# A change to a kernel

A Trainium2 kernel in raw Bass. Each change is traced through the code before it is run; then its result is given, and at the end why.

## The inputs

From the reference program:

~~~python
D_MODEL = 1024
BATCH = 1
SEQ = 1024
DEPTH = 1
DEC_BATCH = 8
DEC_SEQ = 4
PAST_LEN = 512
PAGE_SIZE = 128
MIX_WIDTH = D_MODEL
GDN_WIDTH = MIX_WIDTH // 2
GDN_HEADS = 4
GDN_DK = GDN_WIDTH // GDN_HEADS
GDN_DV = GDN_WIDTH // GDN_HEADS
GDN_CONV = 4
GDN_CHUNK = 64
DIFF_WIDTH = MIX_WIDTH - GDN_WIDTH
DIFF_HEADS = 4
DIFF_DV = DIFF_WIDTH // DIFF_HEADS
DIFF_DQK = DIFF_DV // 2
Q_BLOCK = 128
D_FF = 2816
FFN_CONV = 3
EPS = 1e-6
COL_GDN_Z = 3 * GDN_WIDTH
COL_GDN_B = 4 * GDN_WIDTH
COL_GDN_A = COL_GDN_B + GDN_HEADS
COL_DIFF = COL_GDN_A + GDN_HEADS
IN_COLS = COL_DIFF + 3 * DIFF_WIDTH
kernel_name = 'hybrid_gdn_diffattn_step'
~~~

The reference program's inputs, by name, type and shape:

~~~text
x_prompt: float32 [1, 1024, 1024]
x_sample: float32 [8, 4, 1024]
state_gdn_conv: float32 [1, 8, 3, 1536]
state_gdn_S: float32 [1, 8, 4, 128, 128]
cache_k: float32 [1, 40, 128, 4, 128]
cache_v: float32 [1, 40, 128, 4, 128]
page_table: int32 [8, 4]
state_ffn_conv: float32 [1, 8, 2, 5632]
attn_norm_g: float32 [1, 1024]
w_in: float32 [1, 1024, 3592]
gdn_conv_w: float32 [1, 4, 1536]
gdn_A_log: float32 [1, 4]
gdn_dt_bias: float32 [1, 4]
gdn_out_norm_g: float32 [1, 128]
diff_q_norm_g: float32 [1, 64]
diff_k_norm_g: float32 [1, 64]
diff_lambda_q1: float32 [1, 64]
diff_lambda_k1: float32 [1, 64]
diff_lambda_q2: float32 [1, 64]
diff_lambda_k2: float32 [1, 64]
diff_subln_g: float32 [1, 128]
w_out: float32 [1, 1024, 1024]
ffn_norm_g: float32 [1, 1024]
w_up: float32 [1, 1024, 5632]
ffn_conv_w: float32 [1, 3, 5632]
ffn_conv_b: float32 [1, 5632]
w_down: float32 [1, 2816, 1024]
~~~

## The kernel

This version passes the check below. Parts that the changes do not touch are left out, as marked.

~~~python
import math
from contextlib import ExitStack
import concourse.bass as bass
from concourse import mybir
F32 = mybir.dt.float32
F32R = mybir.dt.float32r
BF16 = mybir.dt.bfloat16
I32 = mybir.dt.int32
ALU = mybir.AluOpType
ACT = mybir.ActivationFunctionType
AX = mybir.AxisListType
P = 128
D = 1024
KT = D // P
SEQ = 1024
NB = 8
NL = 4
NS = NB * NL
T = SEQ + NS
NG = 3
TG = T // NG
H = 4
# ... lines 23 to 61 left out
        at = (self.top + 31) // 32 * 32
# ... lines 63 to 73 left out
def hybrid_step(nc, i, o):
# ... lines 75 to 90 left out
    c = {
# ... lines 92 to 94 left out
        "gain": keep.sb("gain", [P, 4]),
# ... lines 96 to 141 left out
def norm_and_projection(nc, i, o, c, feat, ba, x_hi, x_lo, x_scratch, z_scratch, z_out, sem):
# ... lines 143 to 179 left out
    psum = [m.ps(f"proj{s}", [P, NG, 512]) for s in range(2)]
# ... lines 181 to 183 left out
    NJ = 4 * H * NG
# ... lines 185 to 189 left out
    squared, rooted, inverted, diag_made = (sem(f"x_{n}") for n in ("squared", "rooted", "inverted", "diag_made"))
# ... lines 191 to 205 left out
    sq_made, sq_hi_made, sq_lo_made, sq_summed, sq_rooted, root_inverted, normed = (
        sem(f"h_{x}") for x in ("sq_made", "sq_hi_made", "sq_lo_made", "sq_summed", "sq_rooted", "root_inverted", "normed"))
# ... lines 208 to 222 left out
    def job(j):
        x, h, g = j // (H * NG), j // NG % H, j % NG
        if x == 0:
            return h, g, DH ** -0.5, 0
        if x == 1:
            return 4 * H + h, g, c["gain"][:, 3:4], 1
        if x == 2:
            return H + h, g, 1.0, 0
        return 3 * H + h, g, c["gain"][:, 2:3], 1
    def jobs_in(n, g):
        k = NG * (n - K0 - 2) + g
# ... lines 234 to 238 left out
    def pieces_in(n, g):
        k = NG * (n - Q0) + g
# ... lines 241 to 245 left out
    slots = [(n, g) for n in range(K0, NTILE) for g in range(NG)]
    uses = [use for at in slots for use in [("job", j) for j in jobs_in(*at)] + [("rows", p) for p in pieces_in(*at)]]
# ... lines 248 to 251 left out
    def bank_is_free(pe, kind, x):
# ... lines 253 to 255 left out
        elif uses[u][0] == "job":
# ... lines 257 to 272 left out
    with nc.Block() as block:
        @block.sync
        def _(sp):
# ... lines 276 to 311 left out
            for n in range(K0, NTILE):
# ... lines 313 to 319 left out
                if n >= Q0 + 2:
                    for g in range(NG):
                        for p in pieces_in(n - 2, g):
                            store_rows(sp, p)
            for n in (NTILE - 2, NTILE - 1):
                for g in range(NG):
# ... lines 326 to 333 left out
        def _(pool):
# ... lines 335 to 364 left out
            def square(j):
# ... lines 366 to 368 left out
                elif t < 4 * H:
# ... lines 370 to 391 left out
        def _(act):
# ... lines 393 to 397 left out
            def root_of(t):
# ... lines 399 to 403 left out
                nc.scalar.activation(rms[0:n, t:t + 1], square_sum[0:n, t:t + 1], ACT.Sqrt, bias=c["eps"][0:n, 0:1], scale=1.0
                                     ).then_inc(rooted, 1)
# ... lines 406 to 471 left out
            def square_root(j):
                _, _, _, e = job(j)
                act.wait_ge(sq_summed, j + 1)
                if j >= 2:
                    act.wait_ge(normed, j - 1)
# ... lines 477 to 493 left out
            for n in range(K0, NTILE):
                s = n % 2
                if n == K0:
                    for g in range(NG):
# ... lines 498 to 501 left out
                if n < V0 or Q0 <= n < Z0:
# ... lines 503 to 507 left out
                    nc.scalar.copy(feat[:, t, :].rearrange("p (g t) -> p g t", g=NG), psum[s][:, :, 0:TG]).then_inc(evacuated, 1)
                elif n < Q0:
# ... lines 510 to 512 left out
                    nc.scalar.copy(buf[:, n - V0, 0:T].rearrange("p (g t) -> p g t", g=NG), psum[s][:, :, 0:TG]).then_inc(evacuated, 1)
                else:
# ... lines 515 to 518 left out
                    nc.scalar.copy(acc[s][:, 0:T].rearrange("p (g t) -> p g t", g=NG), psum[s][:, :, 0:TG]).then_inc(evacuated, 1)
# ... lines 520 to 531 left out
        def _(dve):
# ... lines 533 to 539 left out
            def inverse(t):
                n = rows_of(t)
                dve.wait_ge(rooted, t + 1)
# ... lines 543 to 563 left out
            for j, scale in enumerate((DH ** 0.5, (1.0 - LAM_INIT) * DH ** 0.5, 1.0, HALF ** 0.5)):
                nc.vector.tensor_scalar(c["gain"][:, j:j + 1], psum[0][:, 0, 2 * KT + j:2 * KT + j + 1], scale, None,
# ... lines 566 to 633 left out
            def head_scale(j):
                t, g, gain, _ = job(j)
# ... lines 636 to 639 left out
                nc.vector.scalar_tensor_tensor(out=x, in0=x, scalar=gain, in1=root[j % 2][:, :], op0=ALU.mult, op1=ALU.mult
                                               ).then_inc(normed, 1)
# ... lines 642 to 663 left out
        def _(pe):
# ... lines 665 to 722 left out
            def tile(n, s):
                pe.wait_ge(split_lo, done(n))
                pe.wait_ge(evacuated, done(n - 2))
                for g in range(NG):
# ... lines 727 to 739 left out
            def turn_gates():
                pe.wait_ge(ba_kept, NG)
# ... lines 742 to 766 left out
            def turn_rows(p):
# ... lines 768 to 771 left out
                if p == NT + 1:
                    pe.wait_ge(normed, 2 * H * NG)
# ... lines 774 to 778 left out
            for n in range(K0, NTILE):
# ... lines 780 to 782 left out
                for g in range(NG):
                    mm = project_group(nc, psum[s][:, g, 0:TG], g, w_hi[s], w_lo[s], x_hi, x_lo)
                    if g == NG - 1:
# ... lines 786 to 797 left out
def chunk_masks(nc, m, sem, n, name):
# ... lines 799 to 801 left out
    def emit(pool):
        blocks = n // NL if n == NS else 1
        width = n // blocks
# ... lines 805 to 808 left out
        for t, fill in ((up, 0.0), (far, NEG)):
            v = t[:, :].rearrange("p (b l) -> p b l", b=blocks)
            pool.affine_select(out=v, in_=v, compare_op=ALU.is_ge, fill=fill, base=0, pattern=[[width, blocks], [1, width]],
                               channel_multiplier=-1).then_inc(ready, 1)
            k += 1
            if blocks > 1:
                pool.wait_ge(ready, k)
                pool.affine_select(out=v, in_=v, compare_op=ALU.is_ge, fill=fill, base=0,
                                   pattern=[[-width, blocks], [0, width]], channel_multiplier=1).then_inc(ready, 1)
# ... lines 818 to 843 left out
def delta_and_attention(nc, i, o, c, feat, ba, key_in, at_scratch, dd_scratch, z_out, S_out, sem):
# ... lines 845 to 853 left out
    S = pair_of("c_S", W4)
# ... lines 855 to 874 left out
    score = [m.ps(f"a_score{x}", [P, SEQ]) for x in range(2)]
# ... lines 876 to 935 left out
    def cols(h, b, at=0):
# ... lines 937 to 955 left out
    with nc.Block() as block:
# ... lines 957 to 1049 left out
        def _(pe):
# ... lines 1051 to 1093 left out
            def turn_keys(n):
                if n == 0:
                    pe.wait_ge(KE_ready, 1)
                elif n == 1:
# ... lines 1098 to 1199 left out
            def scores(a):
# ... lines 1201 to 1206 left out
                for k0 in range(0, n - P, 512):
                    k1 = min(n - P, k0 + 512)
                    for x in range(2):
                        nc.tensor.matmul(score[x][:, k0:k1], q[x], feat[half[x], 4 * H + h, k0:k1], start=True, stop=True)
                for x in range(2):
                    nc.tensor.matmul(score[x][:, n - P:n], q[x], feat[half[x], 4 * H + h, n - P:n], start=True, stop=False)
                for x in range(2):
                    nc.tensor.matmul(score[x][:, n - P:n], ident16[:, :], far16[:, :], start=False, stop=True).then_inc(scored, 1)
# ... lines 1215 to 1291 left out
        def _(act):
# ... lines 1293 to 1304 left out
            def exps(a, x):
                n = (units[a][1] + 1) * P
                act.wait_ge(maxed, 2 * a + x + 1)
                nc.scalar.activation(e[a % NE][x][:, 0:n], score[x][:, 0:n], ACT.Exp, bias=nmax[:, a % NE, x:x + 1],
# ... lines 1309 to 1370 left out
        def _(dve):
# ... lines 1372 to 1437 left out
            def maxima(a):
                n = (units[a][1] + 1) * P
                dve.wait_ge(scored, 2 * a + 2)
                for x in range(2):
                    nc.vector.tensor_reduce(out=nmax[:, a % NE, x:x + 1], in_=score[x][:, 0:n], axis=AX.X, op=ALU.max,
# ... lines 1443 to 1492 left out
def sample_stage(nc, i, o, c, feat, ba, key_in, z_scratch, S_out, o_hi, o_lo, sem):
# ... lines 1494 to 1522 left out
    NBT = 2
# ... lines 1524 to 1528 left out
    keyT = [over_split.sb("p_keyT0", [P, H, PAST]), m_low.sb("p_keyT1", [P, H, PAST])]
    val_wide = [m_low.sb(f"p_val{b}", [P, NPG, GW]) for b in range(4, NV)]
    v_new = m_low.sb("p_v_new", [NS, GW])
    QS = NR + RW
    q_pad = [m_low.sb(f"p_q{t}", [P, H * SB * QS]) for t in range(NBT)]
    q_few = [m.sb(f"p_q_few{t}", [P, H * SB * RW]) for t in range(NBT)]
    zero16 = m.sb("p_zero16", [P, P], BF16)
    e = [m.sb(f"p_e{t}", [P, PAST + NS]) for t in range(NBT)]
    fresh = [m.sb(f"p_fresh{t}", [P, NS]) for t in range(NBT)]
    mapT = m_low.sb("p_mapT", [P, NPG, P])
    mapT_new = m.sb("p_mapTn", [NS, P])
    out_rows = [e[t][:, 0:GW] for t in range(NBT)]
    stat = [m.sb(f"p_stat{t}", [P, 8]) for t in range(NBT)]
    maskT = over_raw.sb("p_maskT", [NS, NBT, P])
    mask_few = mapT[0:NS, 0, 0:NBT * NR].rearrange("p (t r) -> p t r", t=NBT)
    mask = m.sb("p_mask", [P, NBT, NS])
    sign_row = m.sb("p_sign_row", [1, P])
    sign = m.sb("p_sign", [P, 1])
    NH = 2 * H
    SET = 4
    sq = [late.sb(f"o_sq{x}", [P, TG]) for x in range(2)] + [e[x][:, 0:TG] for x in range(2)]
    sq_few = [sq[t][:, 0:H * SB * NL].rearrange("p (h n) -> p h n", h=H) for t in range(NBT)]
    o_junk = sq[0][:, 0:DH]
    roots_few = [m.sb(f"o_roots_few{t}", [P, H, SB * NL]) for t in range(NBT)]
    strip = late.sb("o_strip", [P, NS + 1])
    spread_r = late.sb("o_spread_r", [P, NH, P], F32R)
    o_eps = m.sb("o_eps", [P, 1])
    z_few = late.sb("o_z_few", [P, H, NS])
    roots = late.sb("o_roots", [P, TG])
    roots_hi = [late.sb(f"o_roots_hi{x}", [P, TG], F32R) for x in range(2)]
    roots_lo = [late.sb(f"o_roots_lo{x}", [P, TG], F32R) for x in range(2)]
    head_out = [feat[:, t if t < H else 2 * H + t, :] for t in range(NH)]
    zT = feat[:, 4 * H:5 * H, 0:SEQ]
    GROUPS = [slice(0, TG), slice(TG, 2 * TG), slice(2 * TG, SEQ), slice(SEQ, T)]
    bank_a, bank_b = m.ps("s_bank_a", [P, 512]), m.ps("s_bank_b", [P, 512])
    key_ps = [m.ps(f"p_key_ps{x}", [P, 512]) for x in range(2)]
    score = [m.ps(f"p_score{t}", [P, 512]) for t in range(NBT)]
    fresh_ps = [m.ps(f"p_fresh_ps{t}", [P, 512]) for t in range(NBT)]
    state_in, state_out = sem("s_state_in"), sem("s_state_out")
    masks_ready, rows_ready, zero_made, pe_done = (sem(f"s_{n}") for n in ("masks_ready", "rows_ready", "zero_made", "pe_done"))
    act_done, dve_done, q_rows_put, decayed = (sem(f"s_{n}") for n in ("act_done", "dve_done", "q_rows_put", "decayed"))
    PE = {n: k + 1 for k, n in enumerate("first kv_turned A AA DT w vn qS o S0 S1 S2 S3 S4 S5 S6 S7 o_turned".split())}
    SC = {n: k + 1 for k, n in enumerate("gb e_row eg ET w o_sq o o_root".split())}
    DV = {n: k + 1 for k, n in enumerate(
        "fold w_zero q_zero far own arg dec KE AT PT nbeg kbg kdec vb I_AT A I_AA DT vn spread0 spread1 "
        "S0 S1 S2 S3 S4 S5 S6 S7 o_inverse o_scaled".split())}
    k_in, vn_in = [sem(f"p_k_in{s}") for s in range(NK)], sem("p_vn_in")
    v_in = [sem(f"p_v_in{b}") for b in range(NB)]
    made, setup_ps, setup_sb, q_put = sem("p_made"), sem("p_setup_ps"), sem("p_setup_sb"), sem("p_q_put")
    key_turned, key_kept = ([sem(f"p_{n}{x}") for x in range(2)] for n in ("key_turned", "key_kept"))
    scored, fresh_scored, masked, max_parts, maxed, expd, summed, inverse, weight, weighted, map_turned, map_kept, multiplied, out_kept, out_turned, out_added = (
        sem("p_" + n) for n in ("scored fresh_scored masked max_parts maxed expd summed inverse weight weighted map_turned "
                                "map_kept multiplied out_kept out_turned out_added").split())
    w_in, w_high = [sem(f"o_w_in{n}") for n in range(2)], sem("o_w_high")
    gated_few, head_high = sem("o_gated_few"), sem("o_head_high")
    z_in, z_few_in, z_made, strip_zero, strip_made, spread_made = (
        sem(f"o_{x}") for x in ("z_in", "z_few_in", "z_made", "strip_zero", "strip_made", "spread_made"))
    squared, sq_summed, totalled, rooted, inverted, hi_done, lo_done, spread_done, normed, gated = (
        sem(f"o_{x}") for x in ("squared", "sq_summed", "totalled", "rooted", "inverted", "hi_done", "lo_done", "spread", "normed", "gated"))
    few_squared, few_summed, few_rooted, few_inverted, few_normed = (
        sem(f"o_few_{x}") for x in ("squared", "summed", "rooted", "inverted", "normed"))
    def mine(h):
        return slice(h * NS, (h + 1) * NS)
    AT_EROW, AT_GB, AT_ROW, AT_LATER, AT_KK, AT_KQ = 0, P, P + NS, P + 2 * NS, P + 3 * NS, P + 4 * NS
    def first_cols(at, n=NS):
        return bank_a[:, at:at + n]
    def own_tokens(ap):
        return ap.rearrange("p h (b r) -> p h b r", r=WP)[:, :, :, 0:NL]
    def of_sample(ap, h, b):
        return ap[:, h, b * NS:(b + 1) * NS]
    def value(b, j):
        if b < 4:
            return feat[:, H + 2 * b + j // 2, j % 2 * GW:(j % 2 + 1) * GW]
        if b >= NV:
            return key_in[(b - 1) % NK][:, j, :]
        return val_wide[b - 4][:, j, :]
    def width(g):
# ... lines 1606 to 1611 stand in the diff
        return x // 4 * 2 + x % 2, x // 2 % 2
    def rows_of_state(x):
        h, half = head_and_half(x)
        return state[:, :, :].rearrange("p (b h) v -> p b h v", h=H)[:, half * 4:half * 4 + 4, h, :]
    b_gate = ba[0:NS, NT, 0:H]
    g_gate = ba[0:NS, NT, H:2 * H]
    q, k, v = (feat[:, x * H:(x + 1) * H, SEQ:T] for x in range(3))
    def few(t):
        return feat[:, 3 * H:4 * H, SEQ + t * SB * NL:SEQ + (t + 1) * SB * NL]
    with nc.Block() as block:
        @block.sync
        def _(sp):
            sp.dma_start(state[:, :, :], i["state_gdn_S"][0].rearrange("b h k v -> k (b h) v")).then_inc(state_in, 16)
            for b in range(NK, NB):
                sp.wait_ge(key_turned[1], 2 * (b - NK + 1))
                for j in range(NPG):
                    sp.dma_start(key_in[b % NK][j:PAGE:NPG, :, :], load_page(sp, i, c, "cache_k", b, j)).then_inc(k_in[b % NK], 16)
                if b == NK:
                    sp.dma_start(v_new[:, :], o["v_sample"].rearrange("a b l h d -> (a b l) (h d)")).then_inc(vn_in, 16)
                    sp.dma_start(z_few[:, :, :], z_scratch[:, :, SEQ:T]).then_inc(z_few_in, 16)
                    sp.dma_start(zT, z_scratch[:, :, 0:SEQ]).then_inc(z_in, 16)
            for b in range(NV, NB):
                for x in range(2):
                    sp.wait_ge(key_turned[x], 2 * b)
                for j in range(NPG):
                    sp.dma_start(key_in[(b - 1) % NK][j:PAGE:NPG, :, :], load_page(sp, i, c, "cache_v", b, j)).then_inc(v_in[b], 16)
            sp.wait_ge(dve_done, DV["S7"])
            sp.wait_ge(decayed, H)
            for n in range(2):
                sp.dma_start(c["w_raw"][n][:, :, :], i["w_out"][0].rearrange("(k p) n -> p k n", p=P)[:, :, n * P:(n + 1) * P]).then_inc(w_in[n], 16)
            sp.dma_start(o["gdn_S_sample"][0].rearrange("b h k v -> k (b h) v"), state[:, :, :]).then_inc(state_out, 16)
            sp.wait_ge(state_out, 16)
            sp.wait_ge(w_in[1], 16)
        @block.gpsimd
        def _(pool):
            for t, fill in ((up, 1.0), (far_wide, 0.0), (later, 1.0)):
                pool.memset(t[:, :], fill).then_inc(masks_ready, 1)
            pool.wait_ge(masks_ready, 3)
            for t, n, fill in ((up, NS, 0.0), (far_wide, P, NEG)):
                v_ = t[:, :].rearrange("p (b l) -> p b l", l=NL)
                pool.affine_select(out=v_, in_=v_, compare_op=ALU.is_ge, fill=fill, base=0, pattern=[[NL, n // NL], [1, NL]],
                                   channel_multiplier=-1).then_inc(masks_ready, 1)
            v_ = later[:, :].rearrange("p (b l) -> p b l", l=NL)
            pool.affine_select(out=v_, in_=v_, compare_op=ALU.is_ge, fill=0.0, base=-1, pattern=[[-NL, NB], [-1, NL]],
                               channel_multiplier=1).then_inc(masks_ready, 1)
            pool.wait_ge(masks_ready, 6)
            for t, n, fill in ((up, NS, 0.0), (far_wide, P, NEG)):
                v_ = t[:, :].rearrange("p (b l) -> p b l", l=NL)
                pool.affine_select(out=v_, in_=v_, compare_op=ALU.is_ge, fill=fill, base=0, pattern=[[-NL, n // NL], [0, NL]],
                                   channel_multiplier=1).then_inc(masks_ready, 1)
            v_ = later[:, :].rearrange("p (b l) -> p b l", l=NL)
            pool.affine_select(out=v_, in_=v_, compare_op=ALU.is_ge, fill=0.0, base=NL - 1, pattern=[[NL, NB], [0, NL]],
                               channel_multiplier=-1).then_inc(masks_ready, 1)
            pool.wait_ge(masks_ready, 9)
            nc.gpsimd.tensor_tensor(row_g[:, :, :], over(up[:, :], 1, R), over(g_gate, 2, R), ALU.mult).then_inc(rows_ready, 1)
            nc.gpsimd.tensor_tensor(row_b[:, :, :], over(c["ident"][0:NS, 0:NS], 1, R), over(b_gate, 2, R), ALU.mult
                                    ).then_inc(rows_ready, 1)
            pool.memset(zero16[:, :], 0.0).then_inc(zero_made, 1)
            pool.memset(strip[:, :], 0.0).then_inc(strip_zero, 1)
            pool.memset(o_eps[:, :], DH * EPS).then_inc(strip_zero, 1)
            pool.wait_ge(strip_zero, 2)
            pool.memset(strip[:, 1:2], 1.0).then_inc(strip_made, 1)
            for t in (q_pad[0][:, :], q_pad[1][:, :], mask_few):
                pool.memset(t, 0.0).then_inc(made, 1)
            pool.wait_ge(made, 3)
            for t in range(NBT):
                for x in range(2):
                    lo = x * HALF
                    dst = q_pad[t][lo:lo + HALF, :].rearrange("p (h s r) -> p h s r", h=H, s=SB)[:, :, :, x * NL:(x + 1) * NL]
                    src = feat[lo:lo + HALF, 3 * H:4 * H, SEQ + t * SB * NL:SEQ + (t + 1) * SB * NL]
                    ins = nc.gpsimd.tensor_copy(dst, src.rearrange("p h (s l) -> p h s l", s=SB))
                ins.then_inc(q_put, 1)
            for t in range(NBT):
                pool.wait_ge(q_put, NBT)
                nc.gpsimd.tensor_copy(q_few[t][:, :].rearrange("p (a r) -> p a r", r=RW),
                                      q_pad[t][:, :].rearrange("p (a r) -> p a r", r=QS)[:, :, 0:RW]).then_inc(q_put, 1)
# ... lines 1688 to 1720 left out
            def gate(g):
                for t in range(H):
                    pool.wait_ge(normed, NH * g + t + 1)
# ... lines 1724 to 1730 left out
        def _(pe):
# ... lines 1732 to 1749 left out
                        mm = nc.tensor.matmul(bank_b[mine(h), x * DH:(x + 1) * DH], rows[:, h, :], c["ident"][:, :], start=True, stop=True)
                mm.then_inc(pe_done, 1)
            def delta_turn_A():
                pe.wait_ge(dve_done, DV["PT"])
                for h in range(H):
                    mm = nc.tensor.matmul(bank_a[mine(h), 0:NS], AT[mine(h), :], c["ident"][mine(h), mine(h)], start=True, stop=True)
                mm.then_inc(pe_done, 1)
            def delta_square_A():
                pe.wait_ge(dve_done, DV["A"])
                for h in range(H):
                    mm = nc.tensor.matmul(bank_a[mine(h), 0:NS], AT[mine(h), :], A[mine(h), :], start=True, stop=True)
                mm.then_inc(pe_done, 1)
            def delta_invert():
                pe.wait_ge(dve_done, DV["I_AA"])
                pe.wait_ge(zero_made, 1)
                nc.tensor.matmul(bank_a[:, 0:P], zero16[:, :], zero16[:, :], start=True, stop=False)
                for h in range(H):
                    mm = nc.tensor.matmul(bank_a[mine(h), mine(h)], I_AA[mine(h), :], I_AT[mine(h), :], start=False, stop=True)
                mm.then_inc(pe_done, 1)
            def delta_solve():
                pe.wait_ge(dve_done, DV["DT"])
                nc.tensor.matmul(bank_a[:, 0:P], kbg[:, :], DT[:, :], start=True, stop=True).then_inc(pe_done, 1)
            def delta_state():
                nc.tensor.matmul(bank_b[:, 0:DH], DT[:, :], vb[:, :], start=True, stop=False)
                pe.wait_ge(act_done, SC["w"])
                pe.wait_ge(state_in, 16)
                for b in range(NB):
                    for h in range(H):
                        mm = nc.tensor.matmul(bank_b[mine(h), 0:DH], of_sample(w_pad, h, b), state[:, b * H + h, :],
                                              start=False, stop=(b == NB - 1))
                mm.then_inc(pe_done, 1)
                pe.wait_ge(q_rows_put, 1)
                for b in range(NB):
                    for h in range(H):
                        mm = nc.tensor.matmul(bank_a[mine(h), 0:DH], of_sample(q_rows, h, b), state[:, b * H + h, :],
                                              start=(b == 0), stop=False)
                mm.then_inc(pe_done, 1)
            def delta_out():
                pe.wait_ge(dve_done, DV["vn"])
                for h in range(H):
                    mm = nc.tensor.matmul(bank_a[mine(h), 0:DH], PT[mine(h), :], vn[mine(h), :], start=False, stop=True)
                mm.then_inc(pe_done, 1)
            def delta_next(x):
                for y in (x, x + 1):
                    h, half = head_and_half(y)
                    if y < 2:
                        pe.wait_ge(dve_done, DV["spread1"])
                        pe.wait_ge(act_done, SC["o"])
                    else:
                        pe.wait_ge(dve_done, DV[f"S{y - 2}"])
                    nc.tensor.matmul(S_bank(y)[:, :], kdec[mine(h), :], spread[mine(h), half, :, :], start=True, stop=True
                                     ).then_inc(pe_done, 1)
            def turn_delta():
                pe.wait_ge(dve_done, DV["o_scaled"])
                nc.tensor.transpose(bank_b[:, 0:P], o_rows[:, :], c["ident"][:, :]).then_inc(pe_done, 1)
            def sum_few(t):
                pe.wait_ge(few_squared, t + 1)
                nc.tensor.matmul(key_ps[t][:, 0:H * SB * NL], c["ones"][:, :], sq_few[t], start=True, stop=True).then_inc(few_summed, 1)
            def set_up():
                pe.wait_ge(made, 9)
                for t in range(NBT):
                    nc.tensor.transpose(fresh_ps[1][:, t * NS:(t + 1) * NS], maskT[:, t, :], c["ident"][0:NS, 0:NS])
                nc.tensor.matmul(fresh_ps[0][:, 0:1], sign_row[:, :], c["ones"][0:1, 0:1], start=True, stop=True).then_inc(setup_ps, 1)
            def turn_keys(b, spreads=None):
                s = b % NK
                if b >= NK:
                    pe.wait_ge(k_in[s], NPG * 16 * (b // NK))
                for h in range(H):
                    if 2 * b + h // 2 >= 1:
                        pe.wait_ge(key_kept[h % 2], 2 * b + h // 2)
                    for j in range(NPG):
                        mm = nc.tensor.transpose(key_ps[h % 2][:, j * PAGE:(j + 1) * PAGE], key_in[s][:, j, h * DH:(h + 1) * DH],
                                                 c["ident"][:, :])
                    mm.then_inc(key_turned[h % 2], 1)
                    if spreads is not None:
                        spread_roots(spreads + h)
            def score_keys(b):
                t, s = b // SB, b % SB
                if b == SB:
                    pe.wait_ge(rooted, NG)
                if s == 0:
                    nc.tensor.matmul(score[t][:, :], zero16[:, :], over(zero16[:, :], 1, [P, 4, P]), start=True, stop=False)
                for x in range(2):
                    pe.wait_ge(key_kept[x], 2 * b + 2)
                pe.wait_ge(q_put, t + 1)
                for h in range(H):
                    at = h * SB * QS + s * NR
                    mm = nc.tensor.matmul(score[t][h * NR:(h + 1) * NR, :], q_pad[t][:, at:at + NR], keyT[b % 2][:, h, :],
                                          start=False, stop=(s == SB - 1))
                mm.then_inc(scored, 1)
            def score_fresh(t):
                pe.wait_ge(setup_sb, 2)
                pe.wait_ge(q_put, NBT + t + 1)
                if t == 1:
                    pe.wait_ge(normed, NH * NG)
                for h in range(H):
                    mm = nc.tensor.matmul(fresh_ps[t][h * NR:(h + 1) * NR, 0:NS], q_few[t][:, h * NR:(h + 1) * NR], feat[:, 4 * H + h, SEQ:T],
                                          start=True, stop=True)
                mm.then_inc(fresh_scored, 1)
            def turn_map(t):
                pe.wait_ge(weighted, t + 1)
                for j in range(NPG):
                    nc.tensor.transpose(score[t][:, j * P:(j + 1) * P], e[t][:, j * PAGE:(j + 1) * PAGE], c["ident"][:, :])
                nc.tensor.transpose(fresh_ps[t][0:NS, 0:P], e[t][:, PAST:PAST + NS], c["ident"][:, :]).then_inc(map_turned, 1)
            def multiply(t, between=()):
                pe.wait_ge(map_kept, t + 1)
                pe.wait_ge(vn_in, 16)
                nc.tensor.matmul(score[t][:, :], mapT_new[:, :], v_new[:, :], start=True, stop=False)
                for s in range(SB):
                    pe.wait_ge(v_in[t * SB + s], NPG * 16)
                for j in range(NPG):
                    for s in range(SB):
                        mm = nc.tensor.matmul(score[t][s * NR:(s + 1) * NR, :], mapT[:, j, s * NR:(s + 1) * NR],
                                              value(t * SB + s, j), start=False, stop=(j == NPG - 1))
                    if j == 1:
                        for step in between:
                            step()
                mm.then_inc(multiplied, 1)
            def turn_out(t):
                pe.wait_ge(out_kept, t + 1)
                for h in range(H):
                    mm = nc.tensor.transpose(fresh_ps[t][:, h * P:(h + 1) * P], out_rows[t][:, h * DH:(h + 1) * DH], c["ident"][:, :])
                mm.then_inc(out_turned, 1)
            def sum_heads(g):
                n = width(g)
                pe.wait_ge(strip_made, 1)
                pe.wait_ge(zero_made, 1)
                if 1 <= g < NG:
                    pe.wait_ge(rooted, g)
                nc.tensor.matmul(total(g)[:, 0:n], zero16[:, :], over(zero16[:, 0:NS], 1, [P, n // NS, NS]), start=True, stop=False)
                for t in range(NH):
                    pe.wait_ge(squared, NH * g + t + 1)
                    x = sq[t % SET][:, 0:n]
                    at = (t % SET) * NS
                    nc.tensor.matmul(total(g)[at:at + NS, 0:n], strip[:, 1 - t // SET:1 - t // SET + NS], x,
                                     start=False, stop=(t >= SET)).then_inc(sq_summed, 1)
            def spread_roots(use):
                g, t = use // NH, use % NH
                n = width(g)
# ... lines 1889 to 1897 stand in the diff
            delta_first()
            delta_turns()
            delta_turn_A()
            sum_heads(0)
            set_up()
            pe.wait_ge(setup_sb, 2)
            for b in range(NB):
                if b == 0:
                    delta_square_A()
                if b == 1:
                    delta_solve()
                if b == 4:
                    delta_next(0)
                if b == 5:
                    delta_next(4)
                if b == 0:
                    turn_keys(1)
                elif b + 1 < NB:
                    turn_keys(b + 1, SET * (b - 1))
                if b == 0:
                    delta_invert()
                if b == 2:
                    delta_state()
                if b == 3:
                    delta_out()
                if b == 4:
                    delta_next(2)
                if b == 5:
                    delta_next(6)
                score_keys(b)
                if b < 2:
                    sum_heads(b + 1)
                if b % SB == SB - 1:
                    score_fresh(b // SB)
                if b == SB + 1:
                    turn_map(0)
            multiply(0)
            turn_map(1)
            turn_out(0)
            multiply(1, (turn_delta, lambda: sum_few(0)))
            turn_out(1)
            sum_few(1)
        @block.scalar
        def _(act):
            nc.scalar.preload_act_table(ACT.Exp)
            def square(g, t):
                u = NH * g + t
                if u >= SET:
                    act.wait_ge(sq_summed, u - SET + 1)
                nc.scalar.activation(sq[t % SET][:, 0:width(g)], head_out[t][:, GROUPS[g]], ACT.Square).then_inc(squared, 1)
            def keep_keys(b, first=False):
                for h in (0, 2):
                    act.wait_ge(key_turned[0], 2 * b + h // 2 + 1)
                    if b >= 2 and h == 0:
                        act.wait_ge(scored, b - 1)
                    nc.scalar.copy(keyT[b % 2][:, h, :], key_ps[0][:, :]).then_inc(key_kept[0], 1)
                    if first:
                        square(0, h)
                        square(0, h + 1)
            def exps(t):
                act.wait_ge(maxed, t + 1)
                nc.scalar.activation(e[t][:, 0:PAST], score[t][:, :], ACT.Exp, bias=stat[t][:, 2:3], scale=1.0,
                                     accum_out=stat[t][:, 3:4])
                nc.scalar.activation(e[t][:, PAST:PAST + NS], fresh[t][:, :], ACT.Exp, bias=stat[t][:, 2:3], scale=1.0,
                                     accum_out=stat[t][:, 4:5]).then_inc(expd, 1)
            def keep_out(t):
                act.wait_ge(multiplied, t + 1)
                nc.scalar.copy(out_rows[t], score[t][:, :]).then_inc(out_kept, 1)
            def root(g):
                act.wait_ge(sq_summed, NH * (g + 1))
                if g:
                    act.wait_ge(lo_done, g)
                nc.scalar.activation(roots[:, 0:width(g)], total(g)[:, 0:width(g)], ACT.Sqrt, bias=o_eps[:, :], scale=1.0
                                     ).then_inc(rooted, 1)
            def high(g):
                act.wait_ge(inverted, g + 1)
                if g >= 2:
                    act.wait_ge(spread_done, NH * (g - 1))
                nc.scalar.copy(roots_hi[g % 2][:, 0:width(g)], roots[:, 0:width(g)]).then_inc(hi_done, 1)
# ... lines 1977 to 1984 left out
            for t in range(SET, NH):
# ... lines 1986 to 1988 left out
            for b in range(NB):
# ... lines 1990 to 1998 left out
                if b < 2:
                    for t in range(SET):
                        square(b + 1, t)
                    high(b)
                    for t in range(SET, NH):
# ... lines 2004 to 2011 left out
                if b == 3:
                    high(2)
                    act.wait_ge(pe_done, PE["o"])
                    act.wait_ge(sq_summed, NH * NG)
# ... lines 2016 to 2037 left out
            act.wait_ge(gated, H * NG)
# ... lines 2039 to 2043 left out
        def _(dve):
# ... lines 2045 to 2090 left out
                nc.vector.tensor_tensor(I_AA[:, :], bank_a[:, 0:NS], fold[:, :], ALU.add).then_inc(dve_done, 1)
            def delta_inverted():
                dve.wait_ge(pe_done, PE["DT"])
                nc.vector.tensor_copy(DT[:, :], bank_a[:, 0:P]).then_inc(dve_done, 1)
            def delta_new():
                dve.wait_ge(pe_done, PE["vn"])
                nc.vector.tensor_copy(vn[:, :], bank_b[:, 0:DH]).then_inc(dve_done, 1)
            def spread_values():
                dve.wait_ge(dve_done, DV["vn"])
                W = [P, NB // 2, DH]
                for half in range(2):
                    nc.vector.tensor_tensor(spread[:, half, :, :], over(vn[:, :], 1, W), over(own[:, half * 4:half * 4 + 4], 2, W),
                                            ALU.mult).then_inc(dve_done, 1)
            def delta_norm():
                dve.wait_ge(act_done, SC["o_root"])
                nc.vector.reciprocal(o_root[:, :], o_root[:, :]).then_inc(dve_done, 1)
                dve.wait_ge(dve_done, DV["o_inverse"])
                nc.vector.tensor_scalar(o_rows[:, :], o_rows[:, :], o_root[:, :], None, ALU.mult).then_inc(dve_done, 1)
            def delta_gate():
                dve.wait_ge(pe_done, PE["o_turned"])
                dve.wait_ge(z_made, H + 1)
                nc.vector.scalar_tensor_tensor(out=feat[:, 0:H, SEQ:T], in0=bank_b[:, 0:P].rearrange("p (h t) -> p h t", h=H),
                                               scalar=c["gain"][:, 0:1], in1=z_few[:, :, :], op0=ALU.mult, op1=ALU.mult
                                               ).then_inc(gated_few, 1)
            def norm_few(t):
                dve.wait_ge(few_rooted, t + 1)
                nc.vector.reciprocal(roots_few[t][:, :, :], roots_few[t][:, :, :]).then_inc(few_inverted, 1)
                dve.wait_ge(few_inverted, t + 1)
                nc.vector.scalar_tensor_tensor(out=few(t), in0=few(t), scalar=c["gain"][:, 1:2], in1=roots_few[t][:, :, :],
                                               op0=ALU.mult, op1=ALU.mult).then_inc(few_normed, 1)
            def add_state(x):
                dve.wait_ge(pe_done, PE[f"S{x}"])
                dve.wait_ge(decayed, head_and_half(x)[0] + 1)
                rows = rows_of_state(x)
                nc.vector.tensor_tensor(rows, S_bank(x)[:, :].rearrange("p (b v) -> p b v", v=DH), rows, ALU.add).then_inc(dve_done, 1)
            def maxes(t):
                dve.wait_ge(fresh_scored, t + 1)
                nc.vector.tensor_tensor(fresh[t][:, :], fresh_ps[t][:, 0:NS], mask[:, t, :], ALU.add).then_inc(masked, 1)
                nc.vector.tensor_reduce(out=stat[t][:, 0:1], in_=score[t][:, :], axis=AX.X, op=ALU.max)
                dve.wait_ge(masked, t + 1)
                nc.vector.tensor_reduce(out=stat[t][:, 1:2], in_=fresh[t][:, :], axis=AX.X, op=ALU.max).then_inc(max_parts, 1)
                dve.wait_ge(max_parts, t + 1)
                nc.vector.tensor_reduce(out=stat[t][:, 2:3], in_=stat[t][:, 0:2], axis=AX.X, op=ALU.max, negate=True).then_inc(maxed, 1)
            def weigh(t):
                dve.wait_ge(expd, t + 1)
                nc.vector.tensor_tensor(stat[t][:, 5:6], stat[t][:, 3:4], stat[t][:, 4:5], ALU.add).then_inc(summed, 1)
                dve.wait_ge(summed, t + 1)
                nc.vector.reciprocal(stat[t][:, 6:7], stat[t][:, 5:6]).then_inc(inverse, 1)
                dve.wait_ge(inverse, t + 1)
                nc.vector.tensor_tensor(stat[t][:, 7:8], stat[t][:, 6:7], sign[:, :], ALU.mult).then_inc(weight, 1)
                dve.wait_ge(weight, t + 1)
                nc.vector.tensor_scalar(e[t][:, :], e[t][:, :], stat[t][:, 7:8], None, ALU.mult).then_inc(weighted, 1)
            def keep_map(t):
                dve.wait_ge(map_turned, t + 1)
                if t:
                    dve.wait_ge(multiplied, t)
                for j in range(NPG):
                    nc.vector.tensor_copy(mapT[:, j, :].rearrange("p (s h r) -> p h s r", s=SB, h=H),
                                          score[t][:, j * P:(j + 1) * P].rearrange("p (h s r) -> p h s r", h=H, s=SB))
                nc.vector.tensor_copy(mapT_new[:, :].rearrange("p (s h r) -> p h s r", s=SB, h=H),
                                      fresh_ps[t][0:NS, 0:P].rearrange("p (h s r) -> p h s r", h=H, s=SB)).then_inc(map_kept, 1)
            def add_rows(t):
                dve.wait_ge(out_turned, t + 1)
                for h in range(H):
                    own_rows = fresh_ps[t][:, h * P:(h + 1) * P].rearrange("p (s a x l) -> p s a l x", s=SB, x=2, l=NL)[:, :, h]
                    dst = feat[:, 3 * H + h, SEQ + t * SB * NL:SEQ + (t + 1) * SB * NL].rearrange("p (s l) -> p s l", l=NL)
                    nc.vector.tensor_reduce(out=dst, in_=own_rows, axis=AX.X, op=ALU.add).then_inc(out_added, 1)
            def invert(g):
                dve.wait_ge(rooted, g + 1)
                nc.vector.reciprocal(roots[:, 0:width(g)], roots[:, 0:width(g)]).then_inc(inverted, 1)
            def low(g):
                n = width(g)
                dve.wait_ge(hi_done, g + 1)
                nc.vector.tensor_tensor(roots_lo[g % 2][:, 0:n], roots[:, 0:n], r32(roots_hi[g % 2][:, 0:n]), ALU.subtract
                                        ).then_inc(lo_done, 1)
            def norm(use):
# ... lines 2167 to 2173 stand in the diff
            delta_first()
            delta_by_token()
            delta_turned_A()
            for x in range(2):
                nc.vector.tensor_copy(spread_r[:, x * SET:(x + 1) * SET, :], over(c["ident"][:, x:P:NS], 2, [P, SET, P])
                                      ).then_inc(spread_made, 1)
            dve.wait_ge(setup_ps, 1)
            nc.vector.tensor_copy(mask[:, :, :].rearrange("p t k -> p (t k)"), fresh_ps[1][:, 0:NBT * NS]).then_inc(setup_sb, 1)
            nc.vector.tensor_copy(sign[:, :], fresh_ps[0][:, 0:1]).then_inc(setup_sb, 1)
            for b in range(NB):
                if b == 0:
                    delta_squared_A()
                if b == 1:
                    low(0)
                if b == 2:
                    low(1)
                if b == 3:
                    delta_new()
                    spread_values()
                if b == 4:
                    maxes(0)
                    low(2)
                    add_state(0)
                    add_state(1)
                if b == 5:
                    add_state(4)
                    add_state(5)
                if b == 0:
                    keep_keys(1)
                elif b + 1 < NB:
                    keep_keys(b + 1, SET * (b - 1))
                if b == 0:
                    delta_inverted()
                    invert(0)
                if b == 1:
                    invert(1)
                if b == 2:
                    invert(2)
                if b == 4:
                    add_state(2)
                    add_state(3)
                    weigh(0)
                if b == 5:
                    add_state(6)
                    add_state(7)
                    keep_map(0)
            maxes(1)
            weigh(1)
            keep_map(1)
            add_rows(0)
            delta_norm()
            dve.wait_ge(w_high, 1)
            nc.vector.tensor_tensor(c["w_lo"][0][:, :, :], c["w_raw"][0][:, :, :], r32(c["w_hi"][0][:, :, :]), ALU.subtract)
            delta_gate()
            norm_few(0)
            dve.wait_ge(head_high, 1)
            nc.vector.tensor_tensor(o_lo[:, 0, :], head_out[0], r32(o_hi[:, 0, :]), ALU.subtract)
            add_rows(1)
            norm_few(1)
    m.free()
def output_and_mlp(nc, i, o, c, feat, o_hi, o_lo, o_at, feat_at, w_at, h_scratch, g_scratch, x_scratch, sem):
    m = Memory(nc, c["free"])
    hT = feat[:, H:3 * H, :]
    head_out = [feat[:, t if t < H else 2 * H + t, :] for t in range(2 * H)]
    raw, w_hi, w_lo = c["w_raw"], c["w_hi"], c["w_lo"]
    NRW = NB * F_PAD + CF + 1
    Q = 11
    NO = 2 * KT
    HK, HB = KT // 2, T // 2
    HQ = HB // 2
    PROMPT2 = SEQ - HB
    NP = 7
    WR = 5
    TB = 88
    NTB = HB // TB
    OPB = 4 * HK * HB * 2
    def operand(name, at, n, width, parts):
        return tuple(m.at(f"{name}_{x}", [P, parts, width], F32R, at + (x == "lo") * n) for x in ("hi", "lo"))
# ... lines 2252 to 2274 left out
    bank = [pair[b // 2][:, b % 2, :] for b in range(8)]
# ... lines 2276 to 2308 left out
    STEPS = [(g, k) for g in range(NG) for k in KS[g]]
# ... lines 2310 to 2329 left out
    totalled, rooted, inverted, diag_made, spread = (sem(f"hn_{x}") for x in ("totalled", "rooted", "inverted", "diag_made", "spread"))
# ... lines 2331 to 2340 left out
    c_in = [sem(f"dn_c_in{g}") for g in range(NG)]
# ... lines 2342 to 2368 left out
    with nc.Block() as block:
        @block.sync
        def _(sp):
# ... lines 2372 to 2428 left out
            def load_w(u):
# ... lines 2430 to 2432 left out
                elif x:
# ... lines 2434 to 2451 left out
            for u in range(3, len(STEPS)):
# ... lines 2453 to 2464 left out
                for g in range(NG):
# ... lines 2466 to 2528 left out
        def _(act):
# ... lines 2530 to 2544 left out
            def roots(x):
                act.wait_ge(totalled, x + 1)
                at = slice(x * NTB, (x + 1) * NTB)
                nc.scalar.activation(root[:, at], bank[7][0:TB, 480 + x * NTB:480 + (x + 1) * NTB], ACT.Sqrt, bias=c["eps"][0:TB, :], scale=1.0
                                     ).then_inc(rooted, 1)
            def x_high(name, j):
# ... lines 2551 to 2557 left out
                elif name == "P5":
                    act.wait_ge(t1_made, j + 1)
                    src = t1[:, j, :]
                elif name == "P4":
# ... lines 2562 to 2661 left out
            def b_high(u):
# ... lines 2663 to 2675 left out
                elif s == 0:
                    act.wait_ge(up_lo, NP * FT)
                elif s == 1:
                    act.wait_ge(multiplied, turn(LAST, "P2") + 1)
                elif s < 6:
# ... lines 2681 to 2717 left out
            for x, (what, f) in enumerate(Y_ORDER):
# ... lines 2719 to 2723 left out
                elif what == "few":
# ... lines 2725 to 2728 left out
        def _(dve):
# ... lines 2730 to 2757 left out
            def inverse(x):
                at = slice(x * NTB, (x + 1) * NTB)
                dve.wait_ge(rooted, x + 1)
# ... lines 2761 to 2772 left out
            def x_low(name, j):
# ... lines 2774 to 2777 left out
                elif name == "P5":
                    src = t1[:, j, :]
                elif name == "P4":
# ... lines 2781 to 2971 left out
        def _(pe):
# ... lines 2973 to 3075 left out
            def b_free(g, f):
                if g:
                    pe.wait_ge(b_kept, KT * (g - 1) + f + 1)
                elif f == 0:
                    pe.wait_ge(kept_11, FT)
                elif f == 2:
                    pe.wait_ge(kept, 5 * LAST + 4)
                elif f == 4:
                    pe.wait_ge(kept, 5 * FT)
                elif f == 6:
# ... lines 3086 to 3103 left out
            def turn_y(x):
# ... lines 3105 to 3114 left out
                elif what == "few":
# ... lines 3116 to 3161 left out
~~~

## The check

Each version is built for the chip and then run in the instruction-level simulator with its race detector on. The run must end, and the outputs must be finite and agree with the reference within bounds. A version can fail by a data race, a semaphore race, a deadlock, NaN or inf, wrong values, a read of memory that it has not written, or a refusal by the build. The simulator fills memory that was never written with NaN and refuses most reads of bytes that still belong to an earlier tile.

## Change 1, to the kernel above

~~~diff
--- before.py
+++ after.py
@@ -1606,6 +1606,9 @@
         return GROUPS[g].stop - GROUPS[g].start
     def total(g):
         return score[1]
+    def spread_of(use):
+        n = width(use // NH)
+        return fresh_ps[0][:, 5 * NS:5 * NS + n] if use % 2 else fresh_ps[1][:, 0:n]
     def S_bank(x):
         return (bank_b, bank_a)[x % 2]
     def head_and_half(x):
@@ -1889,9 +1892,9 @@
                 if t == 0:
                     pe.wait_ge(lo_done, g + 1)
                     pe.wait_ge(spread_made, 2)
-                if use >= 1:
-                    pe.wait_ge(normed, use)
-                at = fresh_ps[1][:, 0:n]
+                if use >= 2:
+                    pe.wait_ge(normed, use - 1)
+                at = spread_of(use)
                 nc.tensor.matmul(at, spread_r[:, t, :], roots_hi[g % 2][:, 0:n], start=True, stop=False)
                 nc.tensor.matmul(at, spread_r[:, t, :], roots_lo[g % 2][:, 0:n], start=False, stop=True).then_inc(spread_done, 1)
             turn_keys(0)
@@ -2167,7 +2170,7 @@
                 g, t = use // NH, use % NH
                 dve.wait_ge(spread_done, use + 1)
                 x = head_out[t][:, GROUPS[g]]
-                nc.vector.scalar_tensor_tensor(out=x, in0=x, scalar=c["gain"][:, t // H:t // H + 1], in1=fresh_ps[1][:, 0:width(g)],
+                nc.vector.scalar_tensor_tensor(out=x, in0=x, scalar=c["gain"][:, t // H:t // H + 1], in1=spread_of(use),
                                                op0=ALU.mult, op1=ALU.mult).then_inc(normed, 1)
             delta_masks()
             keep_keys(0)
~~~

### Trace

1. The diff, in order.
   - Hunk 1 adds `spread_of(use)`: odd uses get `fresh_ps[0][:, 5*NS:5*NS+n]`, even uses get `fresh_ps[1][:, 0:n]`, with n = `width(use // NH)`.
   - Hunk 2 changes the PE wait from `normed >= use` (from use 1) to `normed >= use - 1` (from use 2). The two matmuls now target `spread_of(use)`.
   - Hunk 3 makes DVE `norm(use)` read `in1=spread_of(use)`. Semaphores involved: `spread_done`, `normed`.

2. Shapes. NS = 32, so the odd start is column 160. TG = 1056/3 = 352, and 160 + 352 = 512, exactly the end of the [P, 512] fp32 bank. Group 2 has width 1024 - 704 = 320 and ends at 480. The offset of 640 bytes is 4-byte aligned. `norm` still has one PSUM input, `in1`, because `x` is in `feat`. All operands are legal, and writer and reader call the same function.

3. Is a spread slot overwritten before it is read? Use 2 writes `fresh_ps[1]` after `normed >= 1`, so norm(0) is done. Use 3 waits for 2, so norm(1) is done. Use 12 waits for 11 (norm(10)), and use 23 waits for 22 (norm(21)). The parity reuse is closed by `pe.wait_ge(normed, use - 1)`. While PE writes one bank, DVE may read the other, which is a separate SRAM.

4. Do the accumulation bits survive? The hi matmul with `start=True` and the lo matmul with `start=False` are adjacent in PE order, so nothing clears the bank between them. `score_fresh(0)` into `fresh_ps[0]` is a complete single-matmul group per head, so a later clear costs it nothing.

5. Could the looser wait race on `roots_hi[g % 2]`? `high(g)` for g = 2 waits `spread_done >= NH*(g-1)` = 8, all of group 0. `low(2)` on DVE follows `hi_done >= 3`, hence the same eight. This closes without `normed`.

6. Who else uses `fresh_ps[0]`? `set_up` writes column 0, read before `setup_sb` reaches 2; PE waits for that ahead of the loop. `score_fresh(0)` writes 0:32, `maxes(0)` reads 0:32, `turn_map(0)` writes 0:128, `keep_map(0)` reads those, `turn_out(0)` writes 0:512, and `add_rows(0)` reads those. The columns below 160 are disjoint from the new slot, but the bank is the same. The Trainium skill's PSUM page states that a TensorE write and a VectorE read in one bank and quadrant collide even at disjoint columns, so order has to come from semaphores.

7. PE at b = 3: `turn_keys(4, 8)` issues spreads 8..11. Use 11 is odd, in `fresh_ps[0][:, 160:512]`, after `normed >= 10`. `delta_out` then waits for `DV["vn"]`, which DVE makes in `delta_new()` before `keep_keys(4, 8)`. `score_keys(3)` waits `key_kept[x] >= 8`, met by keys 0..3, and `q_put >= 1`. `score_fresh(0)` waits `setup_sb >= 2` and `q_put >= 3`; its `normed` wait applies only to `t == 1`. Nothing here requires `normed >= 12`.

8. DVE meanwhile: norm(11) starts only after `spread_done >= 12`, the last increment of spread 11, and reads partitions 0..127 of bank `fresh_ps[0]`. PE can reach the `score_fresh(0)` matmuls, which write `fresh_ps[0][h*NR:..., 0:NS]`, with norm(11) pending or running. No printed edge orders them. The body of DVE `keep_keys` is left out, but norm(11) cannot precede its `spread_done` wait, and PE has no later wait on it.

9. The next trip, b = 4. DVE runs `maxes(0)`, reading `fresh_ps[0][:, 0:NS]`, before `keep_keys(5, 12)`. PE's spread 13 waits `normed >= 12`, satisfied by norm(11), which precedes `maxes(0)`. Its neighbouring `key_kept[1] >= 10` comes from `keep_keys(4, ...)`, also earlier. So spread 13 may write the bank under the `maxes(0)` read: a second unordered pair.

10. At b = 6, spread 21 waits `normed >= 20`, met in `keep_keys(6, 16)`, before `keep_map(0)` reads `fresh_ps[0][0:NS, 0:P]`. It is the same kind of pair. `turn_out(0)` comes after `score_fresh(1)`, which waits `normed >= 24`, so it closes.

11. Could it hang? Each new `normed` threshold is lower than the old one, so no cycle is added. The bytes of the unordered pairs are disjoint, so values would stay right without collision effects. The forecast is a PSUM bank conflict reported as a data race on `fresh_ps[0]`, met first between norm(11) and `score_fresh(0)`.

Verdict before the run: it fails with a data race (chance of passing: 7 in 100).

### Result

The version failed with a data race.

~~~text
PsumBankConflict: PSUM bank conflict (core 0): DVE READ(p_fresh_ps0) and the earlier PE WRITE(p_fresh_ps0) both use PSUM bank 6, partitions 0-31, and nothing orders them: the earlier instruction is PE instruction #4087 and engine DVE is only synchronized with PE instructions through #4078.
Prior Instruction I-9166 :  PE Matmult wait:S[p_q_put]>=3 out=[dt.float32@p_fresh_ps0_set:[[512, 32], [1, 32]]] in=[dt.float32@feat_58_set+17920:[[21120, 128], [1, 32]], dt.float32@p_q_few0_7943_set:[[128, 128], [1, 32]]] start_tensor_calc=True stop_tensor_calc=True tile_size=(128, 32) tile_position=(0, 0) 
Current Instruction I-9648 : DVE TensorScalarPtr wait:S[o_spread]>=12 out=[dt.float32@feat_58_set+3520:[[21120, 128], [1, 352]]] in=[dt.float32@feat_58_set+3520:[[21120, 128], [1, 352]], dt.float32@gain_52_set:[[4, 128], [1, 1]], dt.float32@p_fresh_ps0_set+160:[[512, 128], [1, 352]]] op0=AluOpType.mult reverse0=False op1=AluOpType.mult reverse1=False apply_transpose=False is_tensor_scalar_addr=False is_scalar_tensor_tensor=True is_tensor_tensor_scan=False negate_second_output=False  update:S[o_normed]++1
~~~

## Trying a fix

Step 8 found it: the read by norm(11), `S[o_spread]>=12`, meets score_fresh(0)'s write, PE #4087, ordered only through #4078. score_fresh(0) needs `normed` 12. Steps 9 and 10 need waits before spreads 13 and 21; turn_map(0) also needs `normed` 20, for norm(19).

~~~diff
--- before.py
+++ after.py
@@ -1844,6 +1844,5 @@
                 pe.wait_ge(setup_sb, 2)
                 pe.wait_ge(q_put, NBT + t + 1)
-                if t == 1:
-                    pe.wait_ge(normed, NH * NG)
+                pe.wait_ge(normed, NH * NG if t == 1 else 12)
                 for h in range(H):
                     mm = nc.tensor.matmul(fresh_ps[t][h * NR:(h + 1) * NR, 0:NS], q_few[t][:, h * NR:(h + 1) * NR], feat[:, 4 * H + h, SEQ:T],
@@ -1852,4 +1851,5 @@
             def turn_map(t):
                 pe.wait_ge(weighted, t + 1)
+                pe.wait_ge(normed, 20)
                 for j in range(NPG):
                     nc.tensor.transpose(score[t][:, j * P:(j + 1) * P], e[t][:, j * PAGE:(j + 1) * PAGE], c["ident"][:, :])
@@ -1895,4 +1895,8 @@
                 if use >= 2:
                     pe.wait_ge(normed, use - 1)
+                if use == 13:
+                    pe.wait_ge(masked, 1)
+                if use == 21:
+                    pe.wait_ge(map_kept, 1)
                 at = spread_of(use)
                 nc.tensor.matmul(at, spread_r[:, t, :], roots_hi[g % 2][:, 0:n], start=True, stop=False)
~~~

Each switch between spreads and map work in `fresh_ps[0]` now waits for its last reader: norm(11), the `masked` add, norm(19), then `keep_map(0)`. Each awaited DVE step depends only on PE work issued before the new wait, so no cycle appears in the printed order. The two-bank spread remains. The risk is a left-out step in DVE `keep_keys` or another user of the bank, which seems small. Chance of passing: 90 in 100.

The patched version passed the check.

The run confirms that the reported pair is ordered and that the new waits bring no deadlock; the patched version was not run on a chip. The patch cures the fault and keeps both banks. It gives up the overlap of norm(11) with `score_fresh(0)` and of norm(19) with `turn_map(0)`. No run tested the waits for `masked`, `map_kept` and `normed` 20 alone, so their need is not proven.

## Why change 1 failed

A TensorE write and a VectorE read of one bank and quadrant need an order even at disjoint columns. The rule comes from the message, and the Trainium skill's PSUM page agrees: such a collision gives wrong data and an error, so a run on a chip can go wrong when they overlap. Before the change every spread used `fresh_ps[1]`, and `score_fresh(1)` waited for `normed` 24. The change put the odd spreads into `fresh_ps[0]`, where `score_fresh(0)` writes without a wait for the read by norm(11).

The trace in hindsight. The forecast was right. Steps 7 and 8 decided it, with the exact pair in the message.

Step 8's "PE has no later wait on it" is false as worded: spread 13 waits for `normed` 12 and `score_fresh(1)` for 24. What holds is that no such wait stands before `score_fresh(0)`. Step 8 also passes over the left-out body of `keep_keys`, and says so; the message settles that doubt.

Steps 9 and 10 name two further pairs, spread 13 against `maxes(0)` and spread 21 against `keep_map(0)`. No printed wait orders either, but the left-out ACT loop, whose `key_kept[0]` PE also waits for, was not checked, and neither pair was reported, as the check stopped earlier. The trace misses one more of the same kind: `turn_map(0)` at b = 5 writes `fresh_ps[0]` with no printed wait for norm(19), which reads it. The patched version orders all three by explicit waits.

To carry over. When a second buffer slot is placed in a PSUM bank that other steps use, list every access to that bank. For each pair of accesses by two different engines that share a 32-partition quadrant, one of them to the new slot, find the semaphore waits that order them, directly or through other waits, even where the columns are disjoint.
